# A change to a kernel

A Trainium2 kernel in Tile for eight cores. Each change is traced through the code before it is run; then its result is given, and at the end why.

## The inputs

From the reference program:

~~~python
D_MODEL = 1024
BATCH = 1
SEQ = 1024
DEPTH = 2
N_A_LAYERS = DEPTH // 2
N_B_LAYERS = DEPTH - N_A_LAYERS
M_EXPAND = 2
M_D_INNER = M_EXPAND * D_MODEL
M_HEADDIM = 64
M_HEADS = M_D_INNER // M_HEADDIM
M_GROUPS = 4
M_D_STATE = 128
M_D_CONV = 4
M_CHUNK = 128
M_CONV_DIM = M_D_INNER + 2 * M_GROUPS * M_D_STATE
M_IN_DIM = 2 * M_D_INNER + 2 * M_GROUPS * M_D_STATE + M_HEADS
SB_HEAD_DIM = 64
SB_HEADS = D_MODEL // SB_HEAD_DIM
SB_WIDTH = SB_HEADS * SB_HEAD_DIM
SB_BLOCK = 128
EPS = 1e-6
kernel_name = 'yoco_mamba2_stickbreaking_adaln'
_drawn_inputs = setup_float32
def setup_float32(seed: int = 0) -> dict:
    key = jax.random.key(0)
    ks = jax.random.split(key, 24)
    f32 = jnp.float32
    def nrm(k, shape, fan_in, mult=1.0):
        return jax.random.normal(k, shape, f32) * (mult * fan_in ** -0.5)
    def gain(k, shape):
        return 1.0 + 0.05 * jax.random.normal(k, shape, f32)
    def small(k, shape):
        return 0.01 * jax.random.normal(k, shape, f32)
    x = jax.random.normal(ks[0], (BATCH, SEQ, D_MODEL), f32)
    c = jax.random.normal(ks[1], (BATCH, D_MODEL), f32)
    ada_w = nrm(ks[2], (DEPTH, D_MODEL, 3 * D_MODEL), D_MODEL, 0.5)
    ada_b = small(ks[3], (DEPTH, 3 * D_MODEL))
    norm_g = gain(ks[4], (DEPTH, D_MODEL))
    m_in_w = nrm(ks[5], (N_A_LAYERS, D_MODEL, M_IN_DIM), D_MODEL)
    m_conv_w = nrm(ks[6], (N_A_LAYERS, M_D_CONV, M_CONV_DIM), M_D_CONV)
    m_conv_b = small(ks[7], (N_A_LAYERS, M_CONV_DIM))
    dt0 = jnp.exp(jax.random.uniform(ks[8], (N_A_LAYERS, M_HEADS), f32,
                                     np.log(1e-3).astype(np.float32), np.log(1e-1).astype(np.float32)))
    m_dt_bias = dt0 + jnp.log(-jnp.expm1(-dt0))
    m_a_log = jnp.log(jax.random.uniform(ks[9], (N_A_LAYERS, M_HEADS), f32, 1.0, 16.0))
    m_d = 1.0 + 0.1 * jax.random.normal(ks[10], (N_A_LAYERS, M_HEADS), f32)
    m_norm_g = gain(ks[11], (N_A_LAYERS, M_D_INNER))
    m_out_w = nrm(ks[12], (N_A_LAYERS, M_D_INNER, D_MODEL), M_D_INNER)
    kv_ada_w = nrm(ks[13], (D_MODEL, 2 * D_MODEL), D_MODEL, 0.5)
    kv_ada_b = small(ks[14], (2 * D_MODEL,))
    kv_norm_g = gain(ks[15], (D_MODEL,))
    kv_w = nrm(ks[16], (D_MODEL, 2 * SB_WIDTH), D_MODEL)
    sb_in_w = nrm(ks[17], (N_B_LAYERS, D_MODEL, 2 * SB_WIDTH), D_MODEL)
    sb_out_w = nrm(ks[18], (N_B_LAYERS, SB_WIDTH, D_MODEL), SB_WIDTH)
    final_g = gain(ks[19], (D_MODEL,))
    return {'x': x, 'c': c, 'ada_w': ada_w, 'ada_b': ada_b, 'norm_g': norm_g,
            'm_in_w': m_in_w, 'm_conv_w': m_conv_w, 'm_conv_b': m_conv_b,
            'm_dt_bias': m_dt_bias, 'm_a_log': m_a_log, 'm_d': m_d,
            'm_norm_g': m_norm_g, 'm_out_w': m_out_w,
            'kv_ada_w': kv_ada_w, 'kv_ada_b': kv_ada_b, 'kv_norm_g': kv_norm_g, 'kv_w': kv_w,
            'sb_in_w': sb_in_w, 'sb_out_w': sb_out_w, 'final_g': final_g}
def setup_float32(seed=0):
    import zlib
    import numpy as np
    out = dict(_drawn_inputs(seed))
    spreads = {}
    factors = {'ada_b': 4.536,
     'm_conv_b': 8.0,
     'm_d': 2.99,
     'm_norm_g': 3.998,
     'kv_ada_b': 8.0,
     'kv_norm_g': 7.829}
    for name, (base, spread) in spreads.items():
        noise = np.random.default_rng([zlib.crc32(name.encode()), seed]).standard_normal(out[name].shape)
        drawn = base * np.exp(spread * noise) if base else spread * noise
        out[name] = __import__('jax').numpy.asarray(drawn.astype(out[name].dtype))
    for name, factor in factors.items():
        out[name] = (out[name] * factor).astype(out[name].dtype)
    return out
def setup_inputs():
    return {k: jnp.asarray(v).astype(jnp.bfloat16) for k, v in setup_float32(0).items()}
~~~

## The kernel

This version passes the check below.

~~~python
import itertools
from contextlib import ExitStack
import concourse.bass as bass
from concourse import mybir
from concourse.libnrt import PhysicalAddress
from concourse.replica_groups import get_dma_mask_from_physical, logical_to_physical_core_id
BF = mybir.dt.bfloat16
F32 = mybir.dt.float32
F16 = mybir.dt.float16
ACT = mybir.ActivationFunctionType
ALU = mybir.AluOpType
GROUPS = [list(range(8))]
EPS = 1e-6
NLE = "natural_log_exp_and_others"
SILU = "silu_and_others"
SPLUS = "softplus"
def input_shard_spec():
    eight = ("core_a", "core_b", "hbm")
    return {
        "c": (None, eight),
        "ada_w": (None, eight, None),
        "kv_ada_w": (eight, None),
    }
def kernel(tc, ins, outs):
    with tc.manual_schedule(engines={mybir.EngineType.Activation}):
        body(tc, ins, outs)
def interleave(*gens):
    live = [[g, n] for g, n in gens]
    while live:
        for item in list(live):
            for _ in range(item[1]):
                try:
                    next(item[0])
                except StopIteration:
                    live.remove(item)
                    break
def run(g):
    for _ in g:
        pass
def body(tc, ins, outs):
    nc = tc.nc
    out = outs[0]
    pid = nc.partition_id()
    grp = pid // 2
    V, S, P, T = nc.vector, nc.scalar, nc.gpsimd, nc.tensor
    es = ExitStack()
    with es:
        cst = es.enter_context(tc.sbuf_pool(name="cst", bufs=1))
        ps = es.enter_context(tc.psum_pool(name="ps", bufs=1))
        esa = ExitStack()
        pa = esa.enter_context(tc.sbuf_pool(name="pa", bufs=1))
        def psum(shape, dt=F32, tag="mm"):
            return ps.tile(shape, dt, tag=tag, bufs={"mm": 3, "pac": 2, "aux": 1, "tr": 2}[tag], name=tag)
        def sb(shape, dt=BF, name=None, pool=None):
            return (pool or cst).tile(shape, dt, name=name)
        def tt(o, a, b, op, eng=None):
            return (eng or V).tensor_tensor(out=o, in0=a, in1=b, op=op)
        def act(o, i, f, **kw):
            return S.activation(out=o, in_=i, func=f, **kw)
        def mm(o, l, r, st, sp, **kw):
            return T.matmul(o, l, r, start=st, stop=sp, **kw)
        def exchange(dst, src, nm, repeat=None, rearrange=None):
            with tc.collective(replica_groups=GROUPS, shared_outs=[dst], sems=1, stream=nm) as cc:
                (s,) = cc.sems
                inc = cc.remote_dma_broadcast_einops(dst, src, remote_sem=s, repeat=repeat, rearrange=rearrange)
                cc.wait_inc(s, inc, acquire=[dst])
        def gather_on_rank0(dst, src, nm):
            with tc.collective(replica_groups=GROUPS, shared_outs=[dst], sems=1, stream=nm) as cc:
                (sem,) = cc.sems
                for arm in tc.SwitchCoreId([mybir.EngineType.Pool]):
                    rank = arm.logical % 8
                    phys = [logical_to_physical_core_id(arm.logical - rank + r, arm.node_id_4) for r in range(8)]
                    to = PhysicalAddress.from_phys(phys[0], node_id=arm.node_id_4)
                    masks = [get_dma_mask_from_physical(p, phys[0]) for p in phys]
                    cc.remote_dma(dst[:, rank, :], src, remote_sem=sem, pid=to.pnc, routing_id=to.rid, dma_engine_mask=masks[rank])
                    if rank == 0:
                        cc.wait_inc(sem, sum(bin(m).count("1") for m in masks), acquire=[dst])
        def pair_share(dst, src, nm):
            with tc.collective(replica_groups=GROUPS, shared_outs=[dst], sems=1, stream=nm) as cc:
                (sem,) = cc.sems
                for arm in tc.SwitchCoreId([mybir.EngineType.Pool]):
                    rank = arm.logical % 8
                    phys = [logical_to_physical_core_id(arm.logical - rank + r, arm.node_id_4) for r in range(8)]
                    inc = 0
                    for r in (rank, rank ^ 1):
                        to = PhysicalAddress.from_phys(phys[r], node_id=arm.node_id_4)
                        cc.remote_dma(dst[:, rank % 2, :], src, remote_sem=sem, pid=to.pnc, routing_id=to.rid,
                                      dma_engine_mask=get_dma_mask_from_physical(phys[rank], phys[r]))
                        inc += bin(get_dma_mask_from_physical(phys[r], phys[rank])).count("1")
                    cc.wait_inc(sem, inc, acquire=[dst])
        pe = esa.enter_context(tc.sbuf_pool(name="pe", bufs=1))
        ccol = sb([128, 1], BF, "ccol")
        xnat = sb([128, 1024], BF, "xnat", pe)
        adaA = sb([128, 2048], BF, "adaA", pe)
        adaB = sb([128, 6144], BF, "adaB", pa)
        prm = [sb([64, 128], BF, f"prm{i}", pe) for i in range(2)]
        S.dma_start(out=ccol[:], in_=ins["c"].rearrange("a p -> p a"))
        nc.sync.dma_start(out=adaA[:], in_=ins["ada_w"][0, :, 0:2048])
        for q in range(2):
            nc.sync.dma_start(out=xnat[64 * q:64 * q + 64, :], in_=ins["x"][0][bass.ds(pid * 64 + 512 * q, 64), :])
        nc.sync.dma_start(out=prm[0][0:48, :], in_=ins["ada_b"].rearrange("l (a p) -> (l a) p", p=128))
        nc.sync.dma_start(out=prm[0][48:64, :], in_=ins["norm_g"].rearrange("l (a p) -> (l a) p", p=128))
        cwr = ins["m_conv_w"][0]
        bc0 = grp * 128 + (pid % 2) * 512
        conv_cols = [pid * 256, pid * 256 + 128, bc0 + 2048]
        rows = [
            (0, ins["kv_ada_b"].rearrange("(a p) -> a p", p=128), 16),
            (16, ins["kv_norm_g"].rearrange("(a p) -> a p", p=128), 8),
            (24, ins["m_norm_g"].rearrange("l (a p) -> (l a) p", p=128), 16),
            (40, ins["final_g"].rearrange("(a p) -> a p", p=128), 8),
        ] + [(48 + 4 * i, cwr[:, bass.ds(c0, 128)], 4) for i, c0 in enumerate(conv_cols)]
        mw = ins["m_in_w"][0].rearrange("(k p) n -> p k n", p=128)
        wBCD = pa.tile([128, 8, 132], BF, name="wBCD")
        wX = pa.tile([128, 8, 256], BF, name="wX")
        wZ = pa.tile([128, 8, 256], BF, name="wZ")
        nc.sync.dma_start(out=wBCD[:, :, 0:128], in_=mw[:, :, bass.ds(bc0 + 4096, 128)])
        for r0, src, n in rows:
            nc.sync.dma_start(out=prm[1][r0:r0 + n, :], in_=src)
        nc.sync.dma_start(out=wBCD[:, :, 128:132], in_=mw[:, :, bass.ds(pid * 4 + 5120, 4)])
        cb = sb([128, 3], BF, "cb")
        nc.sync.dma_start(out=cb[:, 0:2], in_=ins["m_conv_b"][0][bass.ds(pid * 256, 256)].rearrange("(c p) -> p c", p=128))
        nc.sync.dma_start(out=cb[:, 2:3], in_=ins["m_conv_b"][:, bass.ds(bc0 + 2048, 128)].rearrange("a p -> p a"))
        hp3 = sb([128, 3, 4], BF, "hp3")
        for i, n in enumerate(["m_dt_bias", "m_a_log", "m_d"]):
            nc.sync.dma_start(out=hp3[:, i, :], in_=ins[n][0:1, bass.ds(pid * 4, 4)].broadcast_to([128, 4]))
        load_late = lambda: (
            nc.sync.dma_start(out=wX[:], in_=mw[:, :, bass.ds(pid * 256 + 2048, 256)]),
        )
        dtb, alog, dsk = hp3[:, 0, :], hp3[:, 1, :], hp3[:, 2, :]
        ident = sb([128, 128], BF, "ident")
        ones = sb([128, 128], BF, "ones")
        nones = sb([128, 128], F16, "nones")
        smask = sb([128, 128], BF, "smask")
        o1024 = sb([128, 128], BF, "o1024")
        o512 = sb([128, 128], BF, "o512")
        triU = sb([128, 128], BF, "triU")
        ntriI = sb([128, 128], F16, "ntriI")
        epsc = sb([128, 1], F32, "epsc")
        V.memset(ones[:], 1.0)
        V.memset(nones[:], -1.0)
        V.memset(o1024[:], 1.0 / 1024)
        V.memset(o512[:], 1.0 / 512)
        V.memset(epsc[:], EPS)
        P.affine_select(out=ident[:], in_=ones[:], pattern=[[1, 128]], compare_op=ALU.is_equal, fill=0.0, base=0, channel_multiplier=-1)
        P.affine_select(out=triU[:], in_=ones[:], pattern=[[1, 128]], compare_op=ALU.is_ge, fill=0.0, base=0, channel_multiplier=-1)
        ntriU = sb([128, 128], BF, "ntriU")
        P.affine_select(out=ntriU[:], in_=nones[:], pattern=[[1, 128]], compare_op=ALU.is_ge, fill=0.0, base=0, channel_multiplier=-1)
        P.affine_select(out=ntriI[:], in_=nones[:], pattern=[[-1, 128]], compare_op=ALU.is_ge, fill=0.0, base=0, channel_multiplier=1)
        P.memset(smask[:], 0.0)
        P.affine_select(out=smask[:], in_=smask[:], pattern=[[1, 128]], compare_op=ALU.is_gt, fill=-1e30, base=0, channel_multiplier=-1)
        nmask = sb([128, 4, 128], BF, "nmask")
        P.memset(nmask[:], 0.0)
        P.affine_select(out=nmask[:], in_=nmask[:], pattern=[[0, 4], [1, 128]], compare_op=ALU.is_ge, fill=-1e30, base=0, channel_multiplier=-1)
        S.preload_act_table_set(SILU)
        cact = sb([128, 1], BF, "cact")
        act(cact[:], ccol[:], ACT.Silu)
        S.preload_act_table_set(NLE)
        vec = sb([128, 64], F32, "vec")
        pcol = sb([128, 128], F32, "pcol")
        recs = {}
        def ada_part(src, lo, n, nm):
            pt = psum([128, n], F32, "pac")
            for i in range(n):
                mm(pt[:, i:i + 1], src[:, i * 128:(i + 1) * 128], cact[:], True, True)
            part = sb([128, n], F32, "part" + nm)
            V.tensor_copy(out=part[:], in_=pt[:])
            rec = recs[nm] = sb([128, 8, n], F32, "rec" + nm)
            exchange(rec[:], part[:], "ada" + nm, repeat="R p f -> S p R f")
            if nm == "a":
                V.tensor_copy(out=wX[0:1, 0, 0:1], in_=part[0:1, 0:1])
                load_late()
            V.tensor_reduce(out=vec[:, lo:lo + n], in_=rec[:].rearrange("p r f -> p f r"), axis=mybir.AxisListType.X, op=ALU.add)
            tt(vec[:, lo:lo + n], vec[:, lo:lo + n], pcol[:, lo:lo + n], ALU.add)
        def warm(n, src):
            pw = psum([128, 512], tag="pac")
            for _ in range(n):
                mm(pw[:], ident[:], src, True, True)
        def mk_gs(scale_lo, g_lo, nm):
            t = sb([128, 8], F32, "gs" + nm)
            V.scalar_tensor_tensor(out=t[:], in0=vec[:, scale_lo:scale_lo + 8], scalar=1.0, in1=pcol[:, g_lo:g_lo + 8], op0=ALU.add, op1=ALU.mult)
            return t
        xT = sb([128, 2, 8, 64], BF, "xT")
        px = psum([128, 8, 128], BF, "aux")
        for j in range(8):
            T.transpose(px[:, j, :], xnat[:, j * 128:(j + 1) * 128], ident[:])
        for q in range(2):
            V.tensor_copy(out=xT[:, q], in_=px[:, :, 64 * q:64 * q + 64])
        def norm_T(src, pool, nm):
            sq = pool.tile([128, 8, 64], BF, name="sq" + nm)
            tt(sq[:], src, src, ALU.mult)
            pm = psum([128, 64], F32, "aux")
            for j in range(8):
                mm(pm[:], o1024[:], sq[:, j, :], j == 0, j == 7)
            r = pool.tile([128, 64], F32, name="r" + nm)
            act(r[:], pm[:], ACT.Ln, bias=epsc[:])
            act(r[:], r[:], ACT.Exp, scale=-0.5)
            return r
        def bc8(r):
            return r[:].unsqueeze(1).broadcast_to([128, 8, 64])
        def gather_T(src, dst, nm):
            for j in range(0, 8, 4):
                exchange(dst[j // 4][:], src[:, j:j + 4, :], f"g{nm}{j}", repeat="R p j t -> S p j R t")
        hA = [[cst.tile([128, 4, 8, 64], BF, name=f"hA{q}{i}") for i in range(2)] for q in range(2)]
        xn = [sb([128, 8, 64], BF, f"xn{q}") for q in range(2)]
        pp = psum([128, 2, 64], BF, "tr")
        T.transpose(pp[:, 0, :], prm[0][:], ident[0:64, 0:64])
        V.tensor_copy(out=pcol[:, 0:48], in_=pp[:, 0, 0:48])
        V.tensor_copy(out=pcol[:, 64:80], in_=pp[:, 0, 48:64])
        for q in range(2):
            r = norm_T(xT[:, q], cst, f"x{q}")
            tt(xn[q][:], xT[:, q], bc8(r), ALU.mult)
        with tc.high_priority():
            ada_part(adaA, 0, 16, "a")
            gsA = mk_gs(8, 64, "A")
            for q in range(2):
                for j in range(8):
                    if j % 2:
                        act(xn[q][:, j, :], xn[q][:, j, :], ACT.Identity, scale=gsA[:, j:j + 1], bias=vec[:, j:j + 1])
                    else:
                        V.tensor_scalar(out=xn[q][:, j, :], in0=xn[q][:, j, :], scalar1=gsA[:, j:j + 1], scalar2=vec[:, j:j + 1], op0=ALU.mult, op1=ALU.add)
                gather_T(xn[q], hA[q], f"x{q}")
        warm(5, xn[0][:].rearrange("p j t -> p (j t)"))
        V.tensor_copy(out=wZ[0:1, 0, 0:1], in_=xn[1][0:1, 7, 0:1])
        nc.sync.dma_start(out=wZ[:], in_=mw[:, :, bass.ds(pid * 256, 256)])
        pp2 = psum([128, 64], BF, "tr")
        T.transpose(pp2[:, 0:60], prm[1][0:60], ident[0:60, 0:60])
        V.tensor_copy(out=pcol[:, 48:64], in_=pp2[:, 0:16])
        V.tensor_copy(out=pcol[:, 80:124], in_=pp2[:, 16:60])
        cwf = pcol[:, 112:124].rearrange("p (i j) -> p i j", i=3)
        def cols(h, k, t0, n):
            return h[k // 4][:, k % 4, t0 // 64:(t0 + n) // 64, :].rearrange("p a t -> p (a t)")
        def gated(t, ap):
            P.tensor_copy(out=t[0:1, 0, 0:1], in_=ap)
        wO = pa.tile([128, 16, 1024], BF, name="wO")
        wK = sb([128, 8, 128], BF, "wK")
        wV = sb([128, 8, 128], BF, "wV")
        wQ = sb([128, 8, 128], BF, "wQ")
        wG = sb([128, 8, 128], BF, "wG")
        wF = sb([128, 8, 1024], BF, "wF")
        kvw = ins["kv_w"].rearrange("(k p) n -> p k n", p=128)
        sbw = ins["sb_in_w"][0].rearrange("(k p) n -> p k n", p=128)
        adaB6 = adaB[:].rearrange("p (a b) -> p a b", a=6)
        def mk_shift(lo, nm):
            t = sb([128, 8], BF, "sh" + nm)
            V.tensor_copy(out=t[:], in_=vec[:, lo:lo + 8])
            return t
        def scaled(w, gs):
            for k in range(8):
                V.tensor_scalar(out=w[:, k, :], in0=w[:, k, :], scalar1=gs[:, k:k + 1], scalar2=None, op0=ALU.mult)
        def col_bias(pt, w, c0, sh):
            for k in range(8):
                mm(pt, w[:, k, c0:c0 + 128], sh[:, k:k + 1], k == 0, k == 7)
        def row_bias(pt, w, c0, n, sh):
            for k in range(8):
                mm(pt, sh[:, k:k + 1].broadcast_to([128, 128]), w[:, k, c0:c0 + n], k == 0, k == 7)
        dbias = sb([128, 4], F32, "dbias")
        V.tensor_copy(out=dbias[:], in_=dtb)
        aneg = sb([128, 4], F32, "aneg")
        act(aneg[:], alog, ACT.Exp)
        V.tensor_scalar(out=aneg[:], in0=aneg[:], scalar1=-1.0, scalar2=None, op0=ALU.mult)
        diagD = sb([128, 2, 128], BF, "diagD")
        for ct in range(2):
            tt(diagD[:, ct, :].rearrange("p (e f) -> p e f", e=2), ident[:].rearrange("p (e f) -> p e f", e=2),
               dsk[:, 2 * ct:2 * ct + 2].unsqueeze(2).broadcast_to([128, 2, 64]), ALU.mult, eng=P)
        cdiag = sb([128, 2, 4, 128], BF, "cdiag")
        for c in (0, 1):
            tt(cdiag[:, c], ident[:].unsqueeze(1).broadcast_to([128, 4, 128]),
               cwf[:, c, :].unsqueeze(2).broadcast_to([128, 4, 128]), ALU.mult, eng=P)
        mng = sb([128, 16], BF, "mng")
        V.tensor_copy(out=mng[:], in_=pcol[:, 88:104])
        cbf = sb([128, 3], F32, "cbf")
        V.tensor_copy(out=cbf[:], in_=cb[:])
        tmp = esa.enter_context(tc.sbuf_pool(name="tmp", bufs=2, reuse_waits="tile"))
        dt = sb([128, 8, 4], F32, "dt")
        am = sb([128, 8, 4], BF, "am")
        acn = sb([128, 8, 4], F32, "acn")
        wend = sb([128, 8, 4], F32, "wend")
        dec = sb([128, 8, 4], F32, "dec")
        eac = sb([128, 8, 4], F32, "eac")
        def dt_stage(q):
            b = [128, 4, 4]
            cs = slice(4 * q, 4 * q + 4)
            pdt = psum(b, F32, "aux")
            for c in range(4):
                for k in range(8):
                    mm(pdt[:, c, :], cols(hA[q], k, c * 128, 128), wBCD[:, k, 128:132], k == 0, k == 7)
            raw = tmp.tile(b, F32, name="raw")
            tt(raw[:], pdt[:], dbias[:].unsqueeze(1).broadcast_to(b), ALU.add)
            yield
            ax = tmp.tile(b, F32, name="ax")
            act(ax[:], raw[:], ACT.Abs)
            act(ax[:], ax[:], ACT.Exp, scale=-1.0)
            act(ax[:], ax[:], ACT.Ln, bias=1.0)
            yield
            V.scalar_tensor_tensor(out=dt[:, cs], in0=raw[:], scalar=0.0, in1=ax[:], op0=ALU.max, op1=ALU.add)
            tt(am[:, cs], dt[:, cs], aneg[:].unsqueeze(1).broadcast_to(b), ALU.mult)
            pac = psum([128, 2, 4, 4], F32, "aux")
            mm(pac[:, 0], triU[:], am[:, cs], True, True)
            mm(pac[:, 1], ones[:], am[:, cs], True, True)
            V.tensor_scalar(out=acn[:, cs], in0=pac[:, 0], scalar1=-1.0, scalar2=None, op0=ALU.mult)
            tt(wend[:, cs], pac[:, 1], acn[:, cs], ALU.add)
            yield
            act(wend[:, cs], wend[:, cs], ACT.Exp)
            act(dec[:, cs], pac[:, 1], ACT.Exp)
            act(eac[:, cs], acn[:, cs], ACT.Exp, scale=-1.0)
        u = [pa.tile([128, 1028], BF, name=f"u{i}") for i in range(3)]
        for i in range(3):
            V.memset(u[i][:, 0:3], 0.0)
        xbc = [pa.tile([128, 1024], BF, name=f"xbc{i}") for i in range(3)]
        bc = [pa.tile([128, 2, 512], BF, name=f"bc{q}") for q in range(2)]
        sz = pa.tile([128, 8, 256], BF, name="sz")
        wsel = {0: (wX, 0), 1: (wX, 128), 2: (wBCD, 0)}
        conv_pe = {(1, 0), (1, 1)}
        accs = {}
        def inproj_xbc(q, order=(2, 0, 1)):
            for i in order:
                w, c0 = wsel[i]
                pt = psum([128, 512])
                for k in range(8):
                    mm(pt[:], w[:, k, c0:c0 + 128], cols(hA[q], k, 0, 512), k == 0, k == 7)
                o = 3 + 512 * q
                S.copy(u[i][:, o:o + 512], pt[:])
                if (q, i) not in conv_pe:
                    if q:
                        acc = adaB[:, 1024 * (i - 2):1024 * (i - 1)].bitcast(F32)
                    else:
                        acc = tmp.tile([128, 512], F32, name=f"acc{i}", bufs=1)[:]
                    b = 512 * q
                    V.tensor_scalar(out=acc, in0=u[i][:, b:b + 512], scalar1=cwf[:, i, 0:1], scalar2=cbf[:, i:i + 1], op0=ALU.mult, op1=ALU.add)
                    for j in range(1, 4):
                        V.scalar_tensor_tensor(out=acc, in0=u[i][:, b + j:b + j + 512], scalar=cwf[:, i, j:j + 1], in1=acc, op0=ALU.mult, op1=ALU.add)
                    accs[q, i] = acc
                yield
        def silu_xbc(q):
            hs = slice(512 * q, 512 * q + 512)
            for i in (2, 0, 1):
                if (q, i) in conv_pe:
                    pt = psum([128, 512], tag="pac")
                    for j in range(4):
                        mm(pt[:], cdiag[:, i, j, :], u[i][:, 512 * q + j:512 * q + j + 512], j == 0, j == 3)
                    act(xbc[i][:, hs], pt[:], ACT.Silu, bias=cbf[:, i:i + 1])
                else:
                    act(xbc[i][:, hs], accs[q, i], ACT.Silu)
                if i == 2:
                    pair_share(bc[q][:], xbc[i][:, hs], f"bc{q}")
        def z_stage(q):
            for c in range(4):
                pt = psum([128, 256])
                for k in range(8):
                    mm(pt[:], cols(hA[q], k, c * 128, 128), wZ[:, k, :], k == 0, k == 7)
                act(sz[:, 4 * q + c, :], pt[:], ACT.Silu)
        b4 = [128, 4, 128]
        yT = [pa.tile([128, 8, 2, 64], BF, name=f"yT{q}") for q in range(2)]
        state = [None, None]
        sd = {}
        def ssd_a(c):
            ts = slice(c * 128, c * 128 + 128)
            BT, CT = (bc[c // 4][:, i, c % 4 * 128:c % 4 * 128 + 128] for i in range(2))
            pac2 = psum(b4, tag="pac")
            for h in range(4):
                mm(pac2[:, h, :], am[:, c, h:h + 1].broadcast_to([128, 128]), triU[:], h == 0, False, skip_group_check=True)
            mm(pac2[:], ntriU[:], am[:, c, :].unsqueeze(2).broadcast_to(b4), False, False, skip_group_check=True)
            mm(pac2[:], ident[:], nmask[:], False, True, skip_group_check=True)
            psc = psum([128, 128], F32, "aux")
            mm(psc[:], BT, CT, True, True)
            ptr = psum([128, 3, 128], BF, "tr")
            T.transpose(ptr[:, 0, :], xbc[0][:, ts], ident[:])
            T.transpose(ptr[:, 1, :], xbc[1][:, ts], ident[:])
            T.transpose(ptr[:, 2, :], BT, ident[:])
            L = tmp.tile(b4, BF, name="L", bufs=3)
            act(L[:], pac2[:], ACT.Exp)
            sc = tmp.tile([128, 128], BF, name="sc", bufs=3)
            S.copy(sc[:], psc[:])
            xdt = tmp.tile([128, 4, 64], BF, name="xdt", bufs=4)
            tt(xdt[:], ptr[:, 0:2, :].rearrange("p a (b c) -> p (a b) c", b=2), dt[:, c, :].unsqueeze(2).broadcast_to([128, 4, 64]), ALU.mult)
            Bn = xw = None
            if c < 7:
                Bn = tmp.tile([128, 128], BF, name="Bn", bufs=3)
                S.copy(Bn[:], ptr[:, 2, :])
                xw = tmp.tile([128, 4, 64], BF, name="xw", bufs=3)
                tt(xw[:], xdt[:], wend[:, c, :].unsqueeze(2).broadcast_to([128, 4, 64]), ALU.mult, eng=P)
            sd[c] = [L, sc, xdt, Bn, xw]
        def ssd_b(c):
            L, sc, xdt, Bn, xw = sd[c]
            ts = slice(c * 128, c * 128 + 128)
            st = state[0]
            pso = psum([128, 2, 4, 64])
            if c < 7:
                mm(pso[:, 0], Bn[:], xw[:], True, c == 0, skip_group_check=True)
                if c > 0:
                    mm(pso[:, 0], ident[:], state[1][:], False, True, skip_group_check=True)
            if c > 0:
                mm(pso[:, 1], bc[c // 4][:, 1, c % 4 * 128:c % 4 * 128 + 128], st[:], True, True, skip_group_check=True)
            if c < 7:
                st2 = tmp.tile([128, 4, 64], BF, name="st", bufs=2)
                S.copy(st2[:], pso[:, 0])
                if c < 6:
                    sdc = tmp.tile([128, 4, 64], BF, name="sdc")
                    tt(sdc[:], st2[:], dec[:, c + 1, :].unsqueeze(2).broadcast_to([128, 4, 64]), ALU.mult)
                    state[1] = sdc
                state[0] = st2
            yo = None
            if c > 0:
                yo = tmp.tile([128, 4, 64], BF, name="yo")
                tt(yo[:], pso[:, 1], eac[:, c, :].unsqueeze(2).broadcast_to([128, 4, 64]), ALU.mult)
            M = tmp.tile(b4, BF, name="M")
            tt(M[:], L[:], sc[:].unsqueeze(1).broadcast_to(b4), ALU.mult)
            sd[c] = [M, xdt, yo]
        def ssd_c(c):
            M, xdt, yo = sd[c]
            ts = slice(c * 128, c * 128 + 128)
            py = psum([128, 4, 64])
            if c > 0:
                mm(py[:], ident[:], yo[:], True, False, skip_group_check=True)
            for ct in range(2):
                mm(py[:, 2 * ct:2 * ct + 2, :], xbc[ct][:, ts], diagD[:, ct, :], c == 0 and ct == 0, False, skip_group_check=True)
            for h in range(4):
                mm(py[:, h, :], M[:, h, :], xdt[:, h, :], False, h == 3, skip_group_check=True)
            yn = tmp.tile([128, 256], BF, name="yn")
            tt(yn[:], py[:].rearrange("p a b -> p (a b)"), sz[:, c, :], ALU.mult)
            sd[c] = yn
        def ssd_d(c):
            yn = sd.pop(c)
            q, cc = c // 4, c % 4
            pty = psum([128, 2, 128], BF, "tr")
            for ct in range(2):
                T.transpose(pty[:, ct, :], yn[:, ct * 128:(ct + 1) * 128], ident[:])
            S.copy(yT[q][:, 2 * cc:2 * cc + 2].rearrange("p s a t -> p a s t"), pty[:].rearrange("p a (s t) -> p a s t", s=2))
        def ssd():
            ssd_a(0)
            ssd_a(1)
            ssd_b(0)
            for c in range(8):
                if c < 7:
                    ssd_b(c + 1)
                yield
                if c < 6:
                    ssd_a(c + 2)
                yield
                ssd_c(c)
                if c > 0:
                    ssd_d(c - 1)
                yield
            ssd_d(7)
        yall = [sb([128, 8, 2, 64], BF, f"yall{q}") for q in range(2)]
        x1T = [sb([128, 8, 64], F32, f"x1T{q}") for q in range(2)]
        hB = hA
        rowx = []
        def row_stage(q):
            exchange(yall[q][:], yT[q][:], f"y{q}", rearrange="R p S a t -> S p R a t")
            yield
            ya = yall[q][:].rearrange("p (g e) a t -> p g (e a) t", g=4)
            sq = tmp.tile([128, 4, 4, 64], BF, name="ysq")
            tt(sq[:], ya, ya, ALU.mult)
            yb = tmp.tile([128, 4, 4, 64], BF, name="yb")
            tt(yb[:], ya, mng[:].rearrange("p (g e) -> p g e", g=4).unsqueeze(3).broadcast_to([128, 4, 4, 64]), ALU.mult)
            pm = psum([128, 4, 64], F32, "aux")
            for a in range(4):
                mm(pm[:], o512[:], sq[:, :, a, :], a == 0, a == 3)
            if q == 0:
                warm(5, sq[:, 0:2].rearrange("p g e t -> p (g e t)"))
            r = tmp.tile([128, 4, 64], F32, name="yr")
            act(r[:], pm[:], ACT.Ln, bias=epsc[:])
            rb = tmp.tile([128, 4, 64], BF, name="yrb")
            act(rb[:], r[:], ACT.Exp, scale=-0.5)
            tt(yb[:], yb[:], rb[:].unsqueeze(2).broadcast_to([128, 4, 4, 64]), ALU.mult)
            yield
            pos = [psum([128, 4, 64], tag="tr" if q else "mm") for _ in range(2)]
            for d in range(8):
                po = pos[d // 4][:, d % 4, :]
                for k in range(16):
                    mm(po, wO[:, k, d * 128:(d + 1) * 128], yb[:, k // 4, k % 4, :], k == 0, k == 15)
                if d % 2:
                    yield
            if q == 1:
                warm(6, rowx[0])
            for i, po in enumerate(pos):
                n = 4
                ds = slice(n * i, n * i + n)
                t = tmp.tile([128, n, 64], F32, name="x1m")
                tt(t[:], po[:], vec[:, 16 + n * i:16 + n * i + n].unsqueeze(2).broadcast_to([128, n, 64]), ALU.mult)
                tt(x1T[q][:, ds, :], t[:], xT[:, q, ds, :], ALU.add)
            yield
            r = norm_T(x1T[q][:], tmp, "y")
            xn = tmp.tile([128, 8, 64], BF, name="xn1")
            tt(xn[:], x1T[q][:], bc8(r), ALU.mult)
            rowx.append(xn[:].rearrange("p j t -> p (j t)"))
            gather_T(xn, hB[q], f"y{q}")
            yield
        def layer2_weights():
            gsK = mk_gs(56, 80, "K")
            shK = mk_shift(48, "K")
            gsQ = mk_gs(32, 72, "Q")
            shQ = mk_shift(24, "Q")
            pb2 = psum([128, 3], F32, "tr")
            for i, (w, sh) in enumerate([(wK, shK), (wQ, shQ), (wG, shQ)]):
                col_bias(pb2[:, i:i + 1], w, 0, sh)
            V.tensor_copy(out=kqb[:], in_=pb2[:])
            pvb = psum([128, 128], F32, "tr")
            row_bias(pvb[:], wV, 0, 128, shK)
            V.tensor_copy(out=vbias[:], in_=pvb[:])
            for w, gs in ((wK, gsK), (wQ, gsQ), (wV, gsK), (wG, gsQ)):
                scaled(w, gs)
            yield
        L2 = {"K": wK, "Q": wQ, "V": wV, "G": wG}
        kqb = sb([128, 3], F32, "kqb")
        vbias = sb([128, 128], F32, "vbias")
        kT = sb([128, 2, 1024], BF, "kT")
        for h in range(2):
            P.memset(kT[64 - 64 * h:128 - 64 * h, h, :], 0.0)
        qT = sb([128, 1024], BF, "qT")
        sg = sb([128, 1024], BF, "sg")
        vn = sb([128, 8, 128], BF, "vn")
        def kq_stage(q):
            for nm in "KQ":
                pt = psum([128, 512], tag="pac")
                for k in range(8):
                    mm(pt[:], L2[nm][:, k, :], cols(hB[q], k, 0, 512), k == 0, k == 7)
                hs = slice(q * 512, q * 512 + 512)
                if nm == "K":
                    for h in range(2):
                        hp = slice(64 * h, 64 * h + 64)
                        V.tensor_scalar(out=kT[hp, h, hs], in0=pt[hp], scalar1=kqb[hp, 0:1], scalar2=None, op0=ALU.add)
                else:
                    V.tensor_scalar(out=qT[:, hs], in0=pt[:], scalar1=kqb[:, 1:2], scalar2=0.125, op0=ALU.add, op1=ALU.mult)
                yield
        def g_stage(q):
            pt = psum([128, 512], tag="pac")
            for k in range(8):
                mm(pt[:], L2["G"][:, k, :], cols(hB[q], k, 0, 512), k == 0, k == 7)
            V.tensor_scalar(out=graw[:, q * 512:q * 512 + 512], in0=pt[:], scalar1=kqb[:, 2:3], scalar2=None, op0=ALU.add)
        def g_silu(q):
            hs = slice(q * 512, q * 512 + 512)
            e = at.tile([128, 512], F32, name="ge", bufs=2)
            V.tensor_scalar(out=e[:], in0=graw[:, hs], scalar1=-1.0, scalar2=80.0, op0=ALU.mult, op1=ALU.min)
            act(e[:], e[:], ACT.Exp)
            act(e[:], e[:], ACT.Ln, bias=1.0)
            act(e[:], e[:], ACT.Exp, scale=-1.0)
            tt(sg[:, hs], e[:], graw[:, hs], ALU.mult)
        def v_stage(q):
            for c in range(4):
                pt = psum([128, 128], tag="tr")
                for k in range(8):
                    mm(pt[:], cols(hB[q], k, c * 128, 128), L2["V"][:, k, :], k == 0, k == 7)
                tt(vn[:, 4 * q + c, :], pt[:], vbias[:], ALU.add)
                yield
        sp, SS = {}, {}
        def rng(q, i):
            return max(0, i * 128 - 512 * q)
        def logits(q, i, st_only):
            c0 = rng(q, i)
            pts = []
            for h in range(2):
                pt = psum([128, 512], tag="mm" if st_only else next(banks))
                mm(pt[:, 0:512 - c0], kT[:, h, i * 128:i * 128 + 128], qT[:, 512 * q + c0:512 * q + 512], True, st_only, skip_group_check=True)
                pts.append(pt)
            return pts
        def sp_stage(q, at):
            for i in range(4 * q + 3, -1, -1):
                n = 512 - rng(q, i)
                for h, pt in enumerate(logits(q, i, True)):
                    key = (q, h, i)
                    sp[key] = at.tile([128, n], F16, name=f"sp{q}{h}{i}")
                    act(sp[key][:], pt[:, 0:n], ACT.Softplus)
                    if i >= 4 * q:
                        P.affine_select(out=sp[key][:, 0:128], in_=sp[key][:, 0:128], pattern=[[1, 128]], compare_op=ALU.is_gt, fill=0.0, base=0, channel_multiplier=-1)
                    if i == 4 * q + 3:
                        continue
                    up = (q, h, i + 1)
                    if i == 4 * q + 2:
                        SS[key] = sp[up]
                        continue
                    w1 = 512 - rng(q, i + 1)
                    w2 = SS[up].shape[1]
                    t = at.tile([128, w1], F16, name=f"ss{q}{h}{i}")
                    if w1 > w2:
                        V.tensor_copy(out=t[:, 0:w1 - w2], in_=sp[up][:, 0:w1 - w2])
                    tt(t[:, w1 - w2:], sp[up][:, w1 - w2:], SS[up][:], ALU.add)
                    SS[key] = t
                yield
        og = [sb([128, 8, 64], BF, f"og{q}") for q in range(2)]
        banks = itertools.cycle(["mm", "tr", "mm", "tr", "mm", "aux"])
        def exp_stage(q, at):
            po = [psum([128, 512], F32, "pac"), psum([128, 512], F32, "pac")]
            last = 4 * q + 3
            aa = {}
            def pv(lo, hi):
                for i in range(lo, hi):
                    c0 = rng(q, i)
                    for h in range(2):
                        hp = slice(64 * h, 64 * h + 64)
                        mm(po[h][hp, c0:512], vn[:, i, hp], aa[i, h][:, 0:512 - c0], i == 0, i == last, skip_group_check=True)
            for i in range(last + 1):
                c0 = rng(q, i)
                n = 512 - c0
                for h, pt in enumerate(logits(q, i, False)):
                    key = (q, h, i)
                    a = aa[i, h] = at.tile([128, n], BF, name=f"a{q}{h}{i}")
                    w = SS[key].shape[1] if i < last else 0
                    if i >= 4 * q:
                        mm(pt[:, 0:128], ident[:], smask[:], False, False, skip_group_check=True)
                    mm(pt[:, 0:n], ntriI[:], sp[key][:], False, not w, skip_group_check=True)
                    if w:
                        mm(pt[:, n - w:n], nones[:], SS[key][:], False, True, skip_group_check=True)
                    act(a[:, 0:n], pt[:, 0:n], ACT.Exp)
                if i == 6:
                    pv(0, 4)
                yield
            pv(4 * q, last + 1)
            for h in range(2):
                hp = slice(64 * h, 64 * h + 64)
                tt(og[q][hp].rearrange("p s t -> p (s t)"), po[h][hp, :], sg[hp, q * 512:q * 512 + 512], ALU.mult)
        outr = out[0].rearrange("(q r t) f -> q t r f", q=2, r=8)
        def final_stage(q, at):
            oall = at.tile([128, 8, 64], BF, name=f"oall{q}")
            exchange(oall[:], og[q][:], f"o{q}", rearrange="R p S t -> S p R t")
            yield
            x2 = at.tile([128, 8, 64], BF, name=f"x2{q}")
            pos = [psum([128, 8 // (q + 1), 64]) for _ in range(q + 1)]
            for d in range(8):
                po = pos[d * (q + 1) // 8][:, d % (8 // (q + 1)), :]
                for k in range(8):
                    mm(po, wF[:, k, d * 128:(d + 1) * 128], oall[:, k, :], k == 0, k == 7)
            yield
            ptf = psum([64, 8, 128], BF, "tr")
            for i, po in enumerate(pos):
                n = 8 // (q + 1)
                ds = slice(n * i, n * i + n)
                t = at.tile([128, n, 64], F32, name=f"x2m{q}{i}")
                tt(t[:], po[:], vec[:, 40 + n * i:40 + n * i + n].unsqueeze(2).broadcast_to([128, n, 64]), ALU.mult)
                tt(x2[:, ds, :], t[:], x1T[q][:, ds, :], ALU.add)
                for d in range(n * i, n * i + n):
                    T.transpose(ptf[:, d, :], x2[:, d, :], ident[:])
            yield
            sq = at.tile([64, 1024], BF, name=f"sq{q}")
            ss = at.tile([64, 1], F32, name=f"ssq{q}")
            flat = ptf[:].rearrange("p a b -> p (a b)")
            act(sq[:], flat, ACT.Square, accum_out=ss[:])
            act(ss[:], ss[:], ACT.Ln, scale=1.0 / 1024, bias=epsc[0:64])
            act(ss[:], ss[:], ACT.Exp, scale=-0.5)
            ob = at.tile([64, 1024], BF, name=f"ob{q}")
            for e in range(2):
                hs = slice(512 * e, 512 * e + 512)
                V.scalar_tensor_tensor(out=ob[:, hs], in0=flat[:, hs], scalar=ss[:], in1=fgB[:, hs], op0=ALU.mult, op1=ALU.mult)
            for e in range(2):
                hs = slice(512 * e, 512 * e + 512)
                gather_on_rank0(fin[q][:, e], ob[:, hs], f"f{q}{e}")
                nc.sync.dma_start(out=outr[q][:, :, hs], in_=fin[q][:, e])
            yield
        def later_loads():
            ready = hA[1][1][0:1, 0, 0, 0:1]
            for i in (0, 1, 4):
                gated(adaB6[:, i:i + 1, :], ready)
            nc.sync.dma_start(out=adaB[:, 0:1024], in_=ins["ada_w"][0, :, 2048:3072])
            nc.sync.dma_start(out=adaB[:, 1024:4096], in_=ins["ada_w"][1])
            nc.sync.dma_start(out=adaB[:, 4096:6144], in_=ins["kv_ada_w"][:])
            for t, src in [
                (wK, kvw[:, :, bass.ds(pid * 128, 128)]),
                (wV, kvw[:, :, bass.ds(pid * 128 + 1024, 128)]),
                (wQ, sbw[:, :, bass.ds(pid * 128, 128)]),
                (wG, sbw[:, :, bass.ds(pid * 128 + 1024, 128)]),
                (wO, ins["m_out_w"][0].rearrange("(k p) n -> p k n", p=128)),
                (wF, ins["sb_out_w"][0].rearrange("(k p) n -> p k n", p=128)),
            ]:
                if t is wO:
                    ada_part(adaB, 16, 48, "b")
                if t is wK:
                    gated(t, adaB[0:1, 4096:4097])
                elif t is wO:
                    gated(t, recs["b"][0:1, 0, 0:1])
                elif t is wF:
                    gated(t, recs["b"][0:1, 0, 0:1])
                else:
                    gated(t, adaB[0:1, 4096:4097])
                nc.sync.dma_start(out=t[:], in_=src)
        def steps(g, n):
            for _ in range(n):
                next(g, None)
        in0 = inproj_xbc(0)
        steps(in0, 2)
        run(dt_stage(0))
        run(in0)
        later_loads()
        in1 = inproj_xbc(1)
        d1 = dt_stage(1)
        steps(in1, 1)
        with tc.high_priority():
            steps(d1, 1)
        steps(in1, 1)
        with tc.high_priority():
            steps(d1, 2)
        run(in1)
        run(d1)
        S.preload_act_table_set(SILU)
        for q in range(2):
            silu_xbc(q)
            z_stage(q)
            if q == 0:
                run(layer2_weights())
        S.preload_act_table_set(NLE)
        g, r0, r1 = ssd(), row_stage(0), row_stage(1)
        steps(g, 15)
        steps(r0, 1)
        run(g)
        steps(r1, 1)
        steps(r0, 1)
        steps(r0, 1)
        steps(r1, 1)
        run(r0)
        run(r1)
        run(kq_stage(0))
        esa.close()
        at = es.enter_context(tc.sbuf_pool(name="at", bufs=1, reuse_waits="tile"))
        fin = [at.tile([64, 2, 8, 512], BF, name=f"fin{q}") for q in range(2)]
        graw = at.tile([128, 1024], F32, name="graw")
        fgB = at.tile([64, 1024], BF, name="fgB")
        nc.sync.dma_start(out=fgB[:], in_=ins["final_g"][:].unsqueeze(0).broadcast_to([64, 1024]))
        for q in range(2):
            P.tensor_copy(out=fin[q][0:1, 0, 0, 0:1], in_=hA[1][1][0:1, 0, 0, 0:1])
            nc.sync.dma_start(out=fin[q][:].rearrange("t e r f -> t e (r f)").rearrange("t e (r f) -> t e r f", f=1024), in_=ins["sb_out_w"][0][512 * q:512 * q + 512, :].rearrange("(t e r) f -> t e r f", e=2, r=4))
        S.preload_act_table_set(SPLUS)
        run(sp_stage(0, at))
        run(kq_stage(1))
        run(sp_stage(1, at))
        for q in range(2):
            run(v_stage(q))
            g_stage(q)
        S.preload_act_table_set(NLE)
        x0, x1, f0, f1 = exp_stage(0, at), exp_stage(1, at), final_stage(0, at), final_stage(1, at)
        steps(x0, 2)
        g_silu(0)
        run(x0)
        steps(f0, 1)
        steps(x1, 2)
        g_silu(1)
        run(x1)
        steps(f1, 1)
        steps(f0, 2)
        steps(f1, 1)
        run(f0)
        run(f1)
~~~

## The check

Each version is built for the chip and then run in the instruction-level simulator with its race detector on. The run must end, and the outputs must be finite and agree with the reference within bounds. A version can fail by a data race, a semaphore race, a deadlock, NaN or inf, wrong values, a read of memory that it has not written, or a refusal by the build. The simulator fills memory that was never written with NaN and refuses most reads of bytes that still belong to an earlier tile. Tile gives a tile its slot at its first write; tiles of one tag take their slots in the order in which the code first writes them, while other ready work may be reordered; a deadlock over slots is found when the kernel is built. The race detector takes semaphore waits and drains, with what follows from them, as order. Queue order serves between TensorE's matmuls and transposes, except in the row-tile case below; on another engine it does not order a compute instruction's write after an earlier compute instruction's read, whatever the distance. It also counts as data races, when nothing orders them, two engines on one PSUM bank and 32-partition quadrant, reads included; two matmuls from different row tiles of one tiling mode into one bank and quadrant; and two Pool instructions in which different Q7 cores both read or both write the same 16 partitions, the cores being counted from each operand's start partition. A wait on an engine's compute instruction covers its earlier compute instructions. Most reads of SBUF or PSUM bytes last written under another tensor's name are refused, padding included.

## Change 1, to the kernel above

~~~diff
--- before.py
+++ after.py
@@ -321,10 +321,7 @@
                 o = 3 + 512 * q
                 S.copy(u[i][:, o:o + 512], pt[:])
                 if (q, i) not in conv_pe:
-                    if q:
-                        acc = adaB[:, 1024 * (i - 2):1024 * (i - 1)].bitcast(F32)
-                    else:
-                        acc = tmp.tile([128, 512], F32, name=f"acc{i}", bufs=1)[:]
+                    acc = tmp.tile([128, 512], F32, name=f"acc{q}{i}", bufs=1)[:]
                     b = 512 * q
                     V.tensor_scalar(out=acc, in0=u[i][:, b:b + 512], scalar1=cwf[:, i, 0:1], scalar2=cbf[:, i:i + 1], op0=ALU.mult, op1=ALU.add)
                     for j in range(1, 4):
@@ -647,31 +644,28 @@
                 gather_on_rank0(fin[q][:, e], ob[:, hs], f"f{q}{e}")
                 nc.sync.dma_start(out=outr[q][:, :, hs], in_=fin[q][:, e])
             yield
-        def later_loads():
+        def ada_loads():
             ready = hA[1][1][0:1, 0, 0, 0:1]
             for i in (0, 1, 4):
                 gated(adaB6[:, i:i + 1, :], ready)
             nc.sync.dma_start(out=adaB[:, 0:1024], in_=ins["ada_w"][0, :, 2048:3072])
             nc.sync.dma_start(out=adaB[:, 1024:4096], in_=ins["ada_w"][1])
             nc.sync.dma_start(out=adaB[:, 4096:6144], in_=ins["kv_ada_w"][:])
+        def layer2_loads():
             for t, src in [
                 (wK, kvw[:, :, bass.ds(pid * 128, 128)]),
                 (wV, kvw[:, :, bass.ds(pid * 128 + 1024, 128)]),
                 (wQ, sbw[:, :, bass.ds(pid * 128, 128)]),
                 (wG, sbw[:, :, bass.ds(pid * 128 + 1024, 128)]),
+            ]:
+                gated(t, adaB[0:1, 4096:4097])
+                nc.sync.dma_start(out=t[:], in_=src)
+        def out_loads():
+            for t, src in [
                 (wO, ins["m_out_w"][0].rearrange("(k p) n -> p k n", p=128)),
                 (wF, ins["sb_out_w"][0].rearrange("(k p) n -> p k n", p=128)),
             ]:
-                if t is wO:
-                    ada_part(adaB, 16, 48, "b")
-                if t is wK:
-                    gated(t, adaB[0:1, 4096:4097])
-                elif t is wO:
-                    gated(t, recs["b"][0:1, 0, 0:1])
-                elif t is wF:
-                    gated(t, recs["b"][0:1, 0, 0:1])
-                else:
-                    gated(t, adaB[0:1, 4096:4097])
+                gated(t, bc[1][0:1, 0, 0:1])
                 nc.sync.dma_start(out=t[:], in_=src)
         def steps(g, n):
             for _ in range(n):
@@ -680,10 +674,12 @@
         steps(in0, 2)
         run(dt_stage(0))
         run(in0)
-        later_loads()
+        ada_loads()
         in1 = inproj_xbc(1)
         d1 = dt_stage(1)
         steps(in1, 1)
+        layer2_loads()
+        ada_part(adaB, 16, 48, "b")
         with tc.high_priority():
             steps(d1, 1)
         steps(in1, 1)
@@ -697,6 +693,7 @@
             z_stage(q)
             if q == 0:
                 run(layer2_weights())
+        out_loads()
         S.preload_act_table_set(NLE)
         g, r0, r1 = ssd(), row_stage(0), row_stage(1)
         steps(g, 15)
~~~

### Trace

1. Hunks in order.
 - `inproj_xbc`: the accumulator for (q,i)=(1,2) moves from `adaB[:, 0:1024].bitcast(F32)` to a new `tmp` tile. Names become `acc{q}{i}`, bufs=1, 2048 bytes per partition.
 - `later_loads` is split. `ada_loads` has three gates and three DMAs into `adaB`. `layer2_loads` covers wK, wV, wQ and wG, gated by `adaB[0:1, 4096:4097]`. `out_loads` covers wO and wF, with the gate changed from `recs["b"]` to `bc[1][0:1, 0, 0:1]`.
 - Call sites: `ada_loads()` stands where `later_loads()` stood. `layer2_loads()` and `ada_part(adaB, 16, 48, "b")` come after the first step of `in1`. The latter touches tag "pac", `partb`, `recb` and `vec[:,16:64]`. `out_loads()` comes after the q loop and before the NLE preload.

2. New accumulator names. `conv_pe = {(1, 0), (1, 1)}`, so the branch runs for (0,2), (0,0), (0,1) and (1,2). That creates acc02, acc00, acc01 and acc12, one tile per name, so each bufs=1 slot is used once. Could the single slot block? No second tile of any of these names is ever written. The tile is [128,512] fp32 and `u[i][:, b+j:b+j+512]` has 512 columns, so shapes match. The first writer of acc12 is the `V.tensor_scalar` that covers all 512 columns, before the three `scalar_tensor_tensor` updates. Its reader is `act(xbc[i][:, hs], accs[q, i], ACT.Silu)` under the same tile. The in-place updates use an identical pattern on input and output, tracked by Tile.

3. Does acc12 fit? Peak phase, bytes per partition with 32-byte padding.
 - cst: constants, `nmask`, `cact` and small loads 3488; vec and pcol 768; part and rec 2304; gs 96; xT 2048; sqx and rx 2560; hA 16384; xn 2048; four layer-2 weights 8192; wF 16384; shifts, `dbias` and `aneg` 128; diagD, cdiag, mng and cbf 2624; dt family 704; yall 4096; x1T 4096; kqb and vbias 544; kT 4096; qT, sg and vn 6144; og 2048. Sum 78752.
 - pa: adaB 12288, wBCD 2112, wX and wZ 8192, wO 32768, u 6240, xbc 6144, bc 4096, sz 4096, yT 4096. Sum 80032.
 - pe: 2048+4096+512 = 6656.
 - tmp: raw and ax 256; three accs 6144; L 3072; sc 768; xdt 2048; Bn 768; xw 1536; st, sdc and yo 3072; M 2048; yn 1024; ysq and yb 8192; yr 2048; yrb 1024; x1m 2048; sqy and ry 2560; xn1 2048. Sum 38656; with acc12, 40704.
 
 Total 78752+80032+6656+40704 = 206144. The Trainium skill's SBUF page gives about 208 KiB usable, leaving about 6,700. It fits. The later `at` phase gains nothing, since `tmp` closes with `esa`.

4. Removal of the alias. Formerly acc12 overwrote `adaB[:, 0:1024]` after `ada_part` read it. Now `adaB` is written only by gates and DMAs, all before the matmuls of `ada_part(adaB, 16, 48, "b")`. Was any wait needed by others tied to that write? Nothing reads `adaB` as an accumulator any more, so nothing is left hanging.

5. `ada_loads`. The gate elements are `adaB6` blocks 0, 1 and 4, i.e. columns 0, 1024 and 4096, one inside each DMA range (0:1024, 1024:4096, 4096:6144). The gate writes one element on Pool and the DMA overwrites it, a write-after-write that Tile orders. `ready` is `hA[1][1]`, acquired in the x gather before.

6. `layer2_loads`. Each gate reads `adaB[0:1, 4096:4097]`, written under the name `adaB` by the third DMA in `ada_loads`, which comes earlier in the code. The destinations are each first written here. Their readers are in `layer2_weights` (`col_bias`, `row_bias`, `scaled`), run after `silu_xbc(0)` and `z_stage(0)`, later in the code. The gate operands are [1,1] in SBUF, so Pool may take them.

7. `ada_part(..., "b")` moved. Matmuls i = 0, 24 and 47 read columns 0:128, 3072:3200 and 6016:6144; all lie in the loaded 6144. The PSUM tile [128,48] fp32 is 192 bytes, within a bank. `nm == "a"` is false, so `load_late` is not repeated. It writes `vec[:, 16:64]` after reading `pcol[:, 16:64]`. Those columns come from the copies `pcol[:, 0:48]` and `pcol[:, 48:64]`, both earlier in code. Readers of `vec[:,16:64]` are `mk_gs(56...)`, `mk_shift(48...)`, `row_stage` and `final_stage`, all later.

8. Slot order of "pac". Is anything of that tag written between the old and new places? `in1`'s first step uses "mm" for `pt`. `dt_stage`'s variable `pac` uses tag "aux". Next come `silu_xbc(1)`'s two tiles. So the sequence remains ada a, warm, ada b, silu, silu, ssd. No slot cycle: ada b's tile is freed by `V.tensor_copy(out=part[:], in_=pt[:])`, which depends on nothing later.

9. Activation runs in written order. Does a moved block contain an Activation instruction? `ada_part`, `layer2_loads` and `out_loads` use TensorE, Vector, Pool and SP only. The order stays copy of u[2], copy of u[0], the ax chain, and so on. Nothing Activation awaits at these points comes later in the code, so the fixed order and the rest admit one common order, the written one.

10. The high-priority `steps(d1, 1)` can overtake ada b. It reads `hA[1]`, `wBCD[:, k, 128:132]` and `dbias`, and writes "aux" and `raw`; none is touched by ada b. Overtaking changes time only.

11. `out_loads`. `gated(t, bc[1][0:1, 0, 0:1])` runs after `silu_xbc(1)` in the code. `pair_share(bc[q][:], ...)` writes `bc[1]`, with `cc.wait_inc(sem, inc, acquire=[dst])` counting both halves. So is element [0,0,0], sent by the even core, landed before the read? The acquire covers the whole of dst, hence the Pool read has a producer and an order. Nobody writes `bc[1]` again, so there is no later write against this read until `esa` is released, which waits for the tile's accessors.

12. Could the gate on Pool hang across cores? Each core's two sends of bc1 precede its own wait, and the gate depends on that wait. The send needs `xbc[2]` second half, which comes from acc12 and Activation, neither depending on wO or wF. No cycle.

13. Readers of wO and wF. wO is read in `row_stage` after its third resumption, wF in `final_stage`. Both generators run after `out_loads()`, so Tile puts the DMA before the matmuls. The `fin` preload reads `sb_out_w` from DRAM, not wF. Shapes [128,16,1024] and [128,8,1024] match their sources. For wO's memory later reused by `at`, the release follows its TensorE readers.

14. Pool core rule: all gates touch partition 0 with start partition 0 on both operands, so one Q7 core handles them. Neighbouring Pool `tensor_tensor` work for `xw` starts at partition 0 too. Between the gates and this `xw` work, no pair of different cores shares partitions.

15. Dropped reads of `recs["b"]`: the `tensor_reduce` still reads `rec` after the exchange acquire. The gate only delayed traffic.

16. Weighing. No fault was found on the printed lines. The riskiest new access is the Pool read of the remotely written `bc[1]`, closed by `cc.wait_inc(sem, inc, acquire=[dst])`. Next is the added 2 KiB, closed by the sum in step 3, whose margin rests on the approximate 208 KiB. The forecast is a pass, with wO arriving later in time.

Verdict before the run: it passes the check (chance of passing: 90 in 100).

### Result

The version passed the check.

## Why change 1 passed

A near version produced NaN or inf:

~~~text
concourse.bass_interp.WorkerFailure: Worker process crashed during simulation: 1 (exit code 1), 2 (exit code 1), 3 (exit code 1), 4 (exit code 1), 5 (exit code 1), 6 (exit code 1), 7 (exit code 1), 8 (exit code 1)
Worker 1 raised bass_rust.NonfiniteError: the PE array's copy of I-492's weights has 20 nan elements, 0.1220703125%
(The other workers' errors are in this exception's `raised`, and on stderr.)
~~~

From that version to this one:

~~~diff
--- before.py
+++ after.py
@@ -322,8 +322,5 @@
                 S.copy(u[i][:, o:o + 512], pt[:])
                 if (q, i) not in conv_pe:
-                    if q:
-                        acc = adaB[:, 1024 * (i - 2):1024 * (i - 1)].bitcast(F32)
-                    else:
-                        acc = tmp.tile([128, 512], F32, name=f"acc{i}", bufs=1)[:]
+                    acc = tmp.tile([128, 512], F32, name=f"acc{q}{i}", bufs=1)[:]
                     b = 512 * q
                     V.tensor_scalar(out=acc, in0=u[i][:, b:b + 512], scalar1=cwf[:, i, 0:1], scalar2=cbf[:, i:i + 1], op0=ALU.mult, op1=ALU.add)
~~~

The place most easily broken is the moved `ada_part(adaB, 16, 48, "b")`. It now stands after `steps(in1, 1)`, and the first trip of that generator is i=2 with q=1. In the passing kernel that trip wrote its accumulator over `adaB[:, 0:1024]`. It was safe there because `later_loads()` ran the whole `ada_part` "b" before `in1` was stepped.

Apart from the names of the q=0 tiles, the near version differs only in keeping `adaB[:, 1024 * (i - 2):1024 * (i - 1)].bitcast(F32)`. In code order the DMA fills columns 0:1024, the fp32 accumulator replaces them, and then the matmuls for i=0 to 7 read those bytes as bf16 weights. The low half of an fp32 word is arbitrary bits, so some of those bf16 values have an all-ones exponent and are NaN.

The message fits: NaN in the PE array's weights, 20 of 128×128 = 16384, exactly 0.1220703125%. It does not name `adaB` or say which of the eight matmuls I-492 is; the diff ties it to them, since apart from tile names only the place of this accumulator differs. Tile orders accesses as the code writes them, so the overwrite counts as an ordered write and the simulator shows bad data, not a race.

The line `acc = tmp.tile([128, 512], F32, name=f"acc{q}{i}", bufs=1)[:]` gives acc12 its own 2048 bytes and leaves the weights whole. The rule follows from the code.

On a chip. No chip run of this version is shown, and a pass in the simulator leaves that open.

The trace in hindsight. The forecast was right. Step 4 decided it: with the alias gone, `adaB` is written only by gates and DMAs, all before the matmuls of `ada_part` "b". It did not say what the alias would do at the new place, and step 16 ranked the read of `bc[1]` as the riskiest.

Step 3 recounts to 206144 bytes, leaving about 6,700; the build settles the doubt over the margin that step 16 kept.

Step 7's "Readers of `vec[:,16:64]` are" leaves out `mk_gs(32, 72, "Q")` and `mk_shift(24, "Q")`; both stand in `layer2_weights`, also later, so the conclusion holds. Step 6's "Their readers are in `layer2_weights`" likewise leaves out `kq_stage`, `v_stage` and `g_stage`, which read the four weights through `L2`; they also run later, so its conclusion holds. The pass also settles, for the simulator, the `bc[1]` gate and the "pac" slot order. No step rested on left-out lines.

To carry over. When a read of a buffer moves later in a Tile kernel, look for scratch uses of that buffer under a slice or `bitcast` between the old and new places; Tile will order the overwrite first and report no race.
